# A change to a kernel

A Trainium2 kernel in raw Bass. Each change is traced through the code before it is run; then its result is given, and at the end why.

## The inputs

From the reference program:

~~~python
D_MODEL = 2048
BATCH = 1
SEQ = 256
DEPTH = 2
HEAD_DIM = 128
N_HEADS = D_MODEL // HEAD_DIM
A_Q_HEADS = N_HEADS // 2
A_KV_HEADS = A_Q_HEADS // 4
A_HALF_WINDOW = 128
B_HEADS = N_HEADS - A_Q_HEADS
B_CONFIGS = ((128, 1), (512, 4), (2048, 16))
C_HEADS = N_HEADS
GRID_W = 64
NA_KH = 8
NA_KW = 16
RMS_EPS = 1e-5
NEG = -1e30
A_Q_COLS = A_Q_HEADS * HEAD_DIM
A_KV_COLS = A_KV_HEADS * HEAD_DIM
B_COLS = B_HEADS * HEAD_DIM
AB_WIDTH = A_Q_COLS + B_COLS
AB_SPLITS = (A_Q_COLS,
             A_Q_COLS + A_KV_COLS,
             A_Q_COLS + 2 * A_KV_COLS,
             A_Q_COLS + 2 * A_KV_COLS + B_COLS,
             A_Q_COLS + 2 * A_KV_COLS + 2 * B_COLS,
             A_Q_COLS + 2 * A_KV_COLS + 3 * B_COLS)
AB_IN_COLS = A_Q_COLS + 2 * A_KV_COLS + 3 * B_COLS + AB_WIDTH
C_WIDTH = C_HEADS * HEAD_DIM
C_IN_COLS = 4 * C_WIDTH
DEPTH_2 = 1
POOL_WINDOWS = (2, 4, 8, 16)
POOL_GROUPS = 4
POOL_GROUP_DIM = D_MODEL // 16
GDN_HEAD_DIM = 128
GDN_CONV = 4
def setup_inputs(seed=0):
    out = dict(first_inputs(seed))
    for name, value in second_inputs(seed + 1).items():
        if name != "x":
            out[name + "_2"] = value
    return out
def setup_inputs(seed=0):
    import zlib
    import numpy as np
    out = dict(_drawn_inputs(seed))
    spreads = {}
    factors = {'ln_ab': 7.675,
     'sink_a': 4.877,
     'ln_c': 8.0,
     'rpb_c': 4.262,
     'norm1_w_2': 3.823,
     'pool_b_2': 64.0,
     'gdn_norm_w_2': 23.605,
     'lru_conv_b_2': 10.573,
     'lru_ba_2': 200.0,
     'lru_bx_2': 198.16,
     'norm2_w_2': 12.386,
     'final_norm_w_2': 22.687,
     'pool_scale_2': 7.782}
    for name, (base, spread) in spreads.items():
        noise = np.random.default_rng([zlib.crc32(name.encode()), seed]).standard_normal(out[name].shape)
        drawn = base * np.exp(spread * noise) if base else spread * noise
        out[name] = __import__('jax').numpy.asarray(drawn.astype(out[name].dtype))
    for name, factor in factors.items():
        out[name] = (out[name] * factor).astype(out[name].dtype)
    return out
~~~

## The kernel

This version passes the check below. Parts that the changes do not touch are left out, as marked.

~~~python
from contextlib import ExitStack
import concourse.bass as bass
from concourse import mybir
F32, FR = mybir.dt.float32, mybir.dt.float32r
ALU, ACT, AX_X = mybir.AluOpType, mybir.ActivationFunctionType, mybir.AxisListType.X
P = 128
S = 256
D = 2048
NT = S // P
NK = D // P
PANEL = 512
QK = 4
# ... lines 13 to 53 left out
PR_GDN_CONV = PR1
# ... lines 55 to 59 left out
M_LEVEL, M_NAT, M_T, M_LE, M_GT, M_ONES, M_POOLW = 0, 7, 8, 9, 10, 11, 12
class Chain:
    def __init__(self, eng, sem):
        self.eng, self.sem, self.n = eng, sem, 0
# ... lines 64 to 68 left out
    def link(self, ins):
        self.then(ins)
        self.wait()
def program(nc, a):
    ctx = ExitStack()
    with ctx:
        def sb(name, shape, dt=F32):
            return ctx.enter_context(nc.sbuf_tensor(name, shape, dt))
        def sem(name):
            return ctx.enter_context(nc.semaphore(name))
        resid = sb("resid", [P, NT, D])
        act_x = sb("act_x", [P, NK, 2, S], FR)
        act_hi, act_lo = act_x[:, :, 0, :], act_x[:, :, 1, :]
        raw = sb("raw", [P, 4, QK, PANEL])
        w_hi = sb("w_hi", [P, 2, QK, PANEL], FR)
        w_lo = sb("w_lo", [P, 2, QK, PANEL], FR)
        work = sb("work", [P, 28, S])
        ident = sb("ident", [P, P])
        params = sb("params", [P, -(-PR_END // 16) * 16])
        sinks = sb("sinks", [P, HEADS])
        small = sb("small", [P, 256])
        gates = sb("gates", [P, 176])
        ones = sb("ones", [P, P])
        token_scale = sb("token_scale", [P, S])
        scale_diag = sb("scale_diag", [P, NT, P])
        squared = sb("squared", [P, NT, PANEL])
        apart = sb("apart", [P, APART])
        with nc.sbuf_tensor("proj", [P, 64, S], F32) as proj:
            pass
        ff_gate = sb("ff_gate", [P, NK, S])
        ff_x = sb("ff_x", [P, NK, 2, S], FR)
        ff_hi, ff_lo = ff_x[:, :, 0, :], ff_x[:, :, 1, :]
        acc = ctx.enter_context(nc.psum_tensor("acc", [P, 2, 2 * PANEL], F32))
        aux = ctx.enter_context(nc.psum_tensor("aux", [P, 4, PANEL], F32))
        rpb_rows = a["rpb_rows"]
        x_landed = [sem(f"x_landed{i}") for i in range(4)]
        xt_landed = [sem(f"xt_landed{i}") for i in range(4)]
        piece_landed = [sem(f"piece_landed{i}") for i in range(5)]
        x_begun_landed = sem("x_begun_landed")
        begun_hi, begun_lo, begun_x_hi, begun_x_lo = (sem(n) for n in ("begun_hi", "begun_lo", "begun_x_hi", "begun_x_lo"))
        const_landed, sinks_landed, ident_landed = sem("const_landed"), sem("sinks_landed"), sem("ident_landed")
        raw_landed = [sem(f"raw_landed{c}") for c in range(4)]
        hi_ready, lo_ready, w_used = sem("hi_ready"), sem("lo_ready"), sem("w_used")
        low_copied, summed, evacuated = sem("low_copied"), sem("summed"), sem("evacuated")
# ... lines 113 to 119 stand in the diff
        z_ready = sem("z_ready")
        v_turned, v_ready = sem("v_turned"), sem("v_ready")
        scores_ready, biased, neg_max, probs_exp = sem("scores_ready"), sem("biased"), sem("neg_max"), sem("probs_exp")
        probs_ready, probs_turned, probs_out = sem("probs_ready"), sem("probs_turned"), sem("probs_out")
        o_ready, o_out, gated, y_hi, y_lo = (sem(n) for n in ("o_ready", "o_out", "gated", "y_hi", "y_lo"))
        bias_landed = [sem(f"bias_landed{b}") for b in range(2)]
        rpb_landed = [sem(f"rpb_landed{b}") for b in range(2)]
        rpb_spread, bias_masked, mask_landed = sem("rpb_spread"), sem("bias_masked"), sem("mask_landed")
        lnf_landed, mid_landed = sem("lnf_landed"), sem("mid_landed")
        act_chain, dve_chain, pool_chain = sem("act_chain"), sem("dve_chain"), sem("pool_chain")
        out_ready, out_left, stored = sem("out_ready"), sem("out_left"), sem("stored")
        half_done, last_added, last_gain, last_squares, last_var, last_std, last_rstd = (
            sem(n) for n in ("half_done", "last_added", "last_gain", "last_squares", "last_var", "last_std", "last_rstd"))
        conv_begun, conv_done, silu_done = sem("conv_begun"), sem("conv_done"), sem("silu_done")
        lru_pre, lru_sig, lru_ab, lru_m2, lru_mult, lru_gelu, lru_y = (
            sem(n) for n in ("lru_pre", "lru_sig", "lru_ab", "lru_m2", "lru_mult", "lru_gelu", "lru_y"))
        pool_d, pool_mm, pool_y = sem("pool_d"), sem("pool_mm"), sem("pool_y")
        gates_mm, gates_x, gates_exp, gates_w, gates_ln, gates_g, gates_cum, gates_ready = (
            sem(n) for n in ("gates_mm", "gates_x", "gates_exp", "gates_w", "gates_ln", "gates_g", "gates_cum",
                             "gates_ready"))
# ... lines 140 to 147 stand in the diff
            sem(n) for n in ("level_masked", "x_init", "x_turned", "x_copied",
                             "x_next", "w1_ready", "w1_out", "z_ready_inv"))
        x_back_mm, x_back, x_even = sem("x_back_mm"), sem("x_back"), sem("x_even")
        u_mm, u_out, carry_mm, rhs_ready = sem("u_mm"), sem("u_out"), sem("carry_mm"), sem("rhs_ready")
        go_ready, go_sq, go_eps, go_root, go_scaled, go_turned, go_y = (
            sem(n) for n in ("go_ready", "go_sq", "go_eps", "go_root", "go_scaled", "go_turned", "go_y"))
        mid_hi, gdn_split = sem("mid_hi"), sem("gdn_split")
        gw_high, gw_low, gates_out, gates_turned = (
            sem(n) for n in ("gw_high", "gw_low", "gates_out", "gates_turned"))
        ff_conv, ff_gelu, ff_scaled, ff_val, ff_split, final_landed = (
            sem(n) for n in ("ff_conv", "ff_gelu", "ff_scaled", "ff_val", "ff_split", "final_landed"))
        T = lambda b: work[:, 2 * b:2 * b + 2, :]
        E = lambda b: work[:, 4 + 2 * b:6 + 2 * b, :]
        PT = lambda b: work[:, 8 + 2 * b:10 + 2 * b, :]
        AB_K = lambda n: 16 + n // 4 if n < 8 else n + 12 if n < 12 else n + 16
        AB_V = lambda n: 18 + n // 4 if n < 8 else n + 16 if n < 12 else n + 20
        key_tile = lambda layer, n: n + 16 if layer else AB_K(n)
        value_tile = lambda layer, n: n + 32 if layer else AB_V(n)
        needs = lambda layer, n: AT_C + 3 * (n // 4) + 3 if layer else AB_NEEDS[n // 4]
        Vn = lambda b: work[:, 20 + b, :].rearrange("p (k d) -> p k d", k=NT)
        bias = lambda b: work[:, 22 + 2 * b:24 + 2 * b, :]
        cmask = work[:, 26:28, :]
        flat_work, flat_aux = work[:].rearrange("p a s -> p (a s)"), aux[:].rearrange("p a s -> p (a s)")
        def windows(flat, tile):
            at, skip = (tile * S, 0) if tile == 0 else (tile * S - 192, 192)
            return flat[:, at:at + 2 * (S + KEYS_AT)].rearrange("p (t s) -> p t s", t=NT)[:, :, skip:skip + KEYS]
        window = lambda t: slice(t * KEYS_AT, t * KEYS_AT + KEYS)
        keys_of = lambda layer, t: window(t) if layer else slice(0, S)
        by_column = lambda v: v.rearrange("p (r c) -> p c r", r=GRID_H)
        in_columns = lambda v: v.rearrange("p (c r) -> p c r", r=GRID_H)
        from_columns = lambda v: v.rearrange("p a (c r) -> p a r c", r=GRID_H)
        in_rows = lambda v: v.rearrange("p a (r c) -> p a r c", r=GRID_H)
        ss, var, std, rstd = small[:, 0:2], small[:, 2:4], small[:, 4:6], small[:, 6:8]
        parts = gates[:, 156:164].rearrange("p (t i) -> p t i", t=NT)
        parts_f = gates[:, 164:172].rearrange("p (t i) -> p t i", t=NT)
        ss_f, two_var, two_std, two_rstd = small[:, 20:22], small[:, 8:12], small[:, 12:16], small[:, 16:20]
# ... lines 184 to 197 left out
        scaled_tokens = lambda n: token_scale[:].unsqueeze(1).broadcast_to([P, n, S])
# ... lines 199 to 209 left out
        const = lambda i: consts[:, i, :]
# ... lines 211 to 224 left out
        decay_rows = lambda h: wblocks(26 + h % 2, 2)
# ... lines 226 to 228 left out
        g_log, g_beta, g_cum, g_ncum = (by_tile(gates[:, 108 + 12 * i:120 + 12 * i]) for i in range(4))
# ... lines 230 to 260 left out
        place = const(M_PLACE)[:, 0:BASE]
# ... lines 262 to 280 left out
        def _(sp):
# ... lines 282 to 332 left out
            sp.dma_start(ident[:], a["ident"]).then_inc(ident_landed, 16)
# ... lines 334 to 394 left out
        def _(act):
# ... lines 396 to 449 left out
            def root(k):
                act.wait_ge(var_ready, k + 1)
                out, in_ = (two_std, two_var) if k == 2 else (std, var)
# ... lines 453 to 472 left out
            def high_of_x(k, i, gain, x_hi):
                act.wait_ge(turned, 4 * k + i - 3)
                for j in range(4):
# ... lines 476 to 479 left out
                    ins = copy(out, x, scale=params[:, gain + kb:gain + kb + 1])
# ... lines 481 to 551 left out
            def mixers(p, c):
# ... lines 553 to 564 left out
                if (p, c) == (1, 3):
                    act.wait_ge(gates_w, 1)
                    f(g_q, g_w, ACT.Ln)
                    for t in range(NT):
                        ins = f(g_beta[:, t, :], bank[:, t, 6:12], ACT.Sigmoid, scale=two_rstd[:, 2 + t:3 + t])
# ... lines 570 to 577 left out
                if (p, c) == (4, 0):
                    act.wait_ge(lru_sig, LRU_B)
                    act.wait_ge(gates_ready, 1)
                    for b in range(LRU_B):
                        f(proj[:, CONV0 + 12 + b, :], proj[:, CONV0 + b, :], ACT.Exp, scale=c_neg[:, b:b + 1])
                if (p, c) == (4, 1):
                    act.wait_ge(pool_mm, 1)
                    for b in range(LRU_B):
                        ins = f(work[:, b, :], proj[:, CONV0 + b, :], ACT.Tanh, scale=c_pos[:, b:b + 1])
# ... lines 587 to 594 left out
                for n in (2, 3) if at == 22 else (at - 20,) if 20 <= at < 38 and at != 23 else ():
                    if c == 0:
                        act.wait_ge(evacuated, 2 * (AT_IN2 + p))
                    copy(proj[:, CONV0 + n, :], proj[:, Q0 + n, :],
                         scale=params[:, PR_GDN_CONV + 54 + n:PR_GDN_CONV + 54 + n + 1]).then_inc(conv_begun, 1)
# ... lines 600 to 612 left out
                if p >= 7 and c == 1:
                    act.wait_ge(decay_arg, p - 6)
                    for h in (2 * (p - 7), 2 * (p - 7) + 1):
# ... lines 616 to 619 left out
                        for t in range(NT):
                            ins = f(gB[:, 2 * h + t, :], gB[:, 2 * h + t, :], ACT.Exp, bias=g_cum[:, t, h:h + 1])
                    ins.then_inc(decay_exp, 1)
            def middle():
# ... lines 624 to 634 left out
                def beta_values(g):
                    act.wait_ge(gv_turned, g + 1)
                    act.wait_ge(beta_ready, 1)
                    for m in range(4 * g, 4 * g + 4):
                        ins = copy(bV[:, m, :], v_bank(g)[:, (m % 4) * P:(m % 4 + 1) * P],
                                   scale=g_beta1[:, m % 2, m // 2:m // 2 + 1])
# ... lines 641 to 684 left out
            def ffn():
# ... lines 686 to 710 left out
                def last_panels(gp):
# ... lines 712 to 723 left out
                    for t in range(NT):
# ... lines 725 to 729 left out
                        nc.scalar.activation(std[:, t:t + 1], parts[:, t, N_OUT - 1:N_OUT], ACT.Sqrt,
                                             bias=var[:, t:t + 1], scale=1.0 / D).then_inc(last_std, 1)
                        act.wait_ge(last_rstd, t + 1)
                        copy(resid[:, t, LEFT], x_f[:, t, LEFT], scale=rstd[:, t:t + 1]).then_inc(out_left, 1)
# ... lines 734 to 741 left out
            def first_high(i):
                act.wait_ge(xt_landed[i], 16)
                for kb in range(4 * i, 4 * i + 4):
                    ins = copy(act_hi[:, kb, :], xt[:, kb, :], scale=first_gain[:, kb:kb + 1])
# ... lines 746 to 750 left out
            nc.scalar.activation(std, ones[:, 0:NT], ACT.Sqrt).then_inc(chain.sem, 1)
            chain.n += 1
            for k in range(QK):
                act.wait_ge(*((x_begun_landed, 16) if k == 0 else (xt_landed[0], 16)))
                copy(act_hi[:, k, :], xt[:, k, :], scale=first_gain[:, k:k + 1]
# ... lines 756 to 820 left out
        def _(dve):
            chain = Chain(dve, dve_chain)
            tt = nc.vector.tensor_tensor
            ts = nc.vector.tensor_scalar
# ... lines 825 to 840 left out
                    else:
                        split(gp + 1, c - 2)
                    if between:
                        between(c)
            def out_panel(gp, out, between=None, last=False, begun=0, before=None):
                for c in range(4):
                    if before:
                        before(c)
                    if c == 3 and out:
                        dve.wait_ge(w_used, 4 * gp + 4)
                        out()
                    if c < begun:
                        pass
                    elif c < 2:
                        split(gp, c + 2)
                    elif not last:
                        split(gp + 1, c - 2)
                    if between:
                        between(c)
            def to_tokens(tile, bank):
                for t in range(NT):
                    ins = ts(proj[:, tile:tile + 4, t * P:(t + 1) * P], by_head(bank, t), rstd[:, t:t + 1], None, ALU.mult)
                ins.then_inc(evacuated, 2)
            def to_tile(tile, h, n, flip=0):
                out = proj[:, tile + 2 * h:tile + 2 * h + 2, :]
                dve.wait_ge(low_copied, 2 * n + h + 1)
                tt(out, halves(h ^ flip)[:, :, 0, :], out, ALU.add).then_inc(summed, 1)
                dve.wait_ge(summed, 2 * n + h + 1)
                tt(out, out, scaled_tokens(2), ALU.mult).then_inc(evacuated, 1)
            def add_resid(i, parity):
                cols = resid[:, :, bass.ds(i * PANEL, PANEL)]
                tt(cols, cols, acc[:, parity, :].rearrange("p (t n) -> p t n", t=NT), ALU.add).then_inc(evacuated, 2)
            def variance(k, eps):
                dve.wait_ge(squares, 4 * k + 4)
                chain.link(nc.vector.tensor_reduce(ss, parts, AX_X, ALU.add))
# ... lines 876 to 891 stand in the diff
                if k == 1:
                    out, row = in_columns(out), by_column(row)
                nc.vector.tensor_copy(out, row).then_inc(scale_out, 1)
                dve.wait_ge(scale_out, k + 1)
            def first_out(k, tile, n, flip=0):
                def out(h):
                    if h == 0:
                        scale_row(k)
                    to_tile(tile, h, n, flip)
                return out
            def sum_and_gain(gp0, gain, landed):
                def after(i, parity):
                    add_resid(i, parity)
                    if isinstance(i, int) and i == 0:
                        dve.wait_ge(landed, 16)
                    dve.wait_ge(evacuated, 2 * (gp0 + i + 1))
                    cols = bass.ds(i * PANEL, PANEL)
                    tt(x_f[:, :, cols], resid[:, :, cols], gain[:, cols].unsqueeze(1).broadcast_to([P, NT, PANEL]),
                       ALU.mult).then_inc(x_f_ready, 1)
                return after
            def two_norms(k):
                dve.wait_ge(squares, 4 * k + 4)
                dve.wait_ge(squares_of_f, 4)
                nc.vector.tensor_reduce(ss_f, parts_f, AX_X, ALU.add)
                chain.link(nc.vector.tensor_reduce(ss, parts, AX_X, ALU.add))
                chain.link(ts(two_var[:, 0:2], ss, 1.0 / D, 1e-5, ALU.mult, ALU.add))
# ... lines 918 to 925 stand in the diff
                    kb = 4 * i + j
                    out, hi = x_lo[:, kb, :], x_hi[:, kb, :].bitcast(F32)
                    x = aux[:, 2 * (i % 2) + j // 2, (j % 2) * S:(j % 2 + 1) * S]
                    if k == 1:
                        out, hi, x = in_columns(out), in_columns(hi), by_column(x)
                    ins = stt(out, x, params[:, gain + kb:gain + kb + 1], hi, ALU.mult, ALU.subtract)
                ins.then_inc(lo_act, 1)
            def out_panels(k, gp0, out, gain, x_hi, x_lo, paired_up=False, begun=0):
                for i in range(1 if paired_up else 0, N_OUT):
                    def before(c):
                        if c == 1 and i == 1 and paired_up:
                            dve.wait_ge(w_used, 4 * (gp0 + 1) + 2)
                            out(0)
                    def between(c):
                        if c == 2 and i > 0:
                            low_of_x(k, i - 1, gain, x_hi, x_lo)
                    out_panel(gp0 + i, lambda: out(i), between, begun=0 if i else begun, before=before)
                low_of_x(k, N_OUT - 1, gain, x_hi, x_lo)
            def v_out():
                dve.wait_ge(v_turned, 1)
                nc.vector.tensor_copy(work[:, 20:22, :], aux[:, 2, :].rearrange("p (h s) -> p h s", h=2)
                                      ).then_inc(v_ready, 1)
            def bias_and_max(layer, n, b):
                n0 = HEADS * layer
                dve.wait_ge(scores_ready, n0 + n + 1)
                if layer == 0:
                    dve.wait_ge(bias_landed[b], 16 * (n // 2 + 1))
                else:
                    dve.wait_ge(bias_masked, n + 1)
                if not (isinstance(n, int) and n < 2 and layer == 0):
                    dve.wait_ge(probs_exp, n0 + n - 1)
                scores, s, bias_ = T(b), aux[:, b, :].rearrange("p (t s) -> p t s", t=NT), bias(b)
                if layer == 1:
                    scores, s, bias_ = (windows(flat_work, 2 * b), windows(flat_aux, 2 * b),
# ... lines 960 to 963 left out
                if layer == 0:
                    ins = ts(nm(b), mx(b), sinks[:, bass.ds(n, 1)], -1.0, ALU.max, ALU.mult)
                else:
                    ins = ts(nm(b), mx(b), -1.0, None, ALU.mult)
                ins.then_inc(neg_max, 1)
            def normalise(layer, n, b):
                dve.wait_ge(probs_exp, HEADS * layer + n + 1)
                if layer == 0:
                    chain.link(tt(den(b), rs(b), es(b), ALU.add))
                    chain.link(nc.vector.reciprocal(rden(b), den(b)))
                else:
                    chain.link(nc.vector.reciprocal(rden(b), rs(b)))
                for t in range(NT):
                    probs = E(b)[:, t, keys_of(layer, t)]
                    ins = ts(probs, probs, rden(b)[:, t:t + 1], None, ALU.mult)
# ... lines 979 to 1028 left out
            def conv_rows(outs, ins_, taps, biases, n_taps, begun=0):
                for j in range(begun, n_taps):
                    for out, x, tap, bias_ in zip(outs, ins_, taps, biases):
                        w = tap(n_taps - 1 - j)
                        if j == 0 and bias_ is not None:
                            ins = ts(out, x, w, bias_, ALU.mult, ALU.add)
                        elif j == 0:
                            ins = ts(out, x, w, None, ALU.mult)
# ... lines 1037 to 1050 left out
            def mixers(p, c):
# ... lines 1052 to 1055 left out
                if (p, c) == (0, 0):
                    for t in range(NT):
                        ins = ts(resid[:, t, :], x_f[:, t, :], two_rstd[:, t:t + 1], None, ALU.mult)
                    ins.then_inc(resid_normed, 1)
                    dve.wait_ge(resid_normed, 1)
                if (p, c) == (0, 1):
                    tt(fold_gates, ident[0:24, 0:12], ident[0:24, 12:24], ALU.add)
                    dve.wait_ge(gw_high, 1)
                    tt(gw_lo, gate_w, gw_hi.bitcast(F32), ALU.subtract).then_inc(gw_low, 1)
                if (p, c) == (1, 1):
                    dve.wait_ge(gates_turned, 1)
                    ab = aux[:, 0, 2 * P:2 * P + 24].rearrange("p (t n) -> p t n", t=NT)
                    for t in range(NT):
                        stt(g_x[:, 6 * t:6 * t + 6], ab[:, t, 0:6], two_rstd[:, 2 + t:3 + t], dt_bias, ALU.mult, ALU.add)
                    chain.link(ts(g_x[:, 12:18], params[:, PR_LAM:PR_LAM + LRU_B], -1.0, None, ALU.mult))
                    chain.link(stt(g_eq, g_x, -1.0, g_x, ALU.mult, ALU.max))
                    ts(g_u, g_eq, -1.0, None, ALU.mult).then_inc(gates_x, 1)
                if (p, c) == (1, 2):
                    dve.wait_ge(gates_exp, 1)
                    chain.link(ts(g_w, g_u, 1.0, None, ALU.add))
                    chain.link(ts(g_eq, g_w, 1.0, None, ALU.is_equal))
                    stt(g_rc, g_w, -1.0, g_eq, ALU.add, ALU.add).then_inc(gates_w, 1)
                    dve.wait_ge(gates_w, 1)
                    chain.link(nc.vector.reciprocal(g_rc, g_rc))
                if (p, c) == (1, 3):
# ... lines 1081 to 1086 left out
                    for t in range(NT):
                        ins = stt(g_log[:, t, :], g_x[:, 6 * t:6 * t + 6], -1.0, exp_a_log, ALU.mult, ALU.mult)
                    ins.then_inc(gates_g, 1)
                    ts(c_neg, g_x[:, 12:18], -8.0, None, ALU.mult)
                    ts(c_pos, g_x[:, 12:18], 8.0, None, ALU.mult)
                if (p, c) == (2, 2):
                    dve.wait_ge(gates_cum, 1)
                    nc.vector.tensor_copy(g_cum, by_tile(aux[:, 0, 64:76]))
                    ts(g_ncum, by_tile(aux[:, 0, 64:76]), -1.0, None, ALU.mult)
                    nc.vector.tensor_copy(g_rest, aux[:, 0, 80:86]).then_inc(gates_ready, 1)
                if (p, c) == (2, 1):
                    dve.wait_ge(pool_mm, 1)
                    for g in range(POOL_G):
                        ins = ts(proj[:, U0 + g, :], aux[:, 2 + g // 2, (g % 2) * S:(g % 2 + 1) * S],
                                 params[:, PR_PB + g:PR_PB + g + 1], params[:, PR_PS + g:PR_PS + g + 1],
                                 ALU.add, ALU.mult)
                    ins.then_inc(pool_y, 1)
                if 8 <= at < 8 + LRU_B:
                    conv_lru(at - 8)
                if (p, c) == (4, 2):
                    dve.wait_ge(lru_ab, 1)
                    chain.link(tt(m2, lru_a, lru_a, ALU.mult))
                    stt(m2, m2, 1.0, work[:, 0:LRU_B, :], ALU.add, ALU.mult).then_inc(lru_m2, 1)
                if (p, c) == (4, 3):
                    chain.link(tt(i_in, i_in, xc, ALU.mult))
                if (p, c) == (5, 0):
                    dve.wait_ge(lru_mult, 1)
                    chain.link(nc.vector.memset(m2[:, :, 0:1], 1.0))
                    chain.link(tt(i_in, i_in, m2, ALU.mult))
                if (p, c) == (5, 1):
                    for b in range(LRU_B):
                        ins = nc.vector.tensor_tensor_scan(proj[:, SPARE0 + b, :], lru_a[:, b, :], i_in[:, b, :],
                                                           0.0, ALU.mult, ALU.add)
                    chain.link(ins)
                if (p, c) == (5, 3):
                    dve.wait_ge(lru_gelu, 1)
                    tt(m2, xc, gr, ALU.mult).then_inc(lru_y, 1)
                if p >= 7 and c == 0:
                    dve.wait_ge(decay_cum, p - 6)
                    for h in (2 * (p - 7), 2 * (p - 7) + 1):
                        cum = lambda t: aux[:, 0, (h % 2) * S + t * P:(h % 2) * S + (t + 1) * P]
                        tt(gram(h)[:, 0, :], cum(0), const(M_T), ALU.add)
                        tt(gram(h)[:, 2, :], cum(1), const(M_T), ALU.add)
# ... lines 1130 to 1144 stand in the diff
                    chain.link(nc.vector.tensor_reduce(inv_norm(x), turned_squares, AX_X, ALU.add))
                    ts(inv_norm(x), inv_norm(x), 1e-6, None, ALU.add).then_inc(ss_eps, 1)
                if p >= 7 and c == 1:
                    x = p - 7
                    dve.wait_ge(ss_root, x + 1)
                    chain.link(nc.vector.reciprocal(inv_norm(x), inv_norm(x)))
                    if x == 1:
                        chain.link(ts(inv_q, inv_q, SCALE, None, ALU.mult))
                        chain.link(tt(inv_q2, inv_q, inv_q, ALU.mult))
                        chain.link(ts(inv_q2, inv_q2, 1.0 / P, None, ALU.mult))
                    if x == 2:
                        chain.link(tt(g_beta1, g_beta, inv_k, ALU.mult))
                        chain.link(tt(g_beta2, g_beta1, inv_k, ALU.mult))
                        ts(g_nbeta, g_beta2, -1.0, None, ALU.mult).then_inc(beta_ready, 1)
                if 20 <= at < 38 and at != 23:
                    conv_qkv(at - 20)
                if at == 22:
                    conv_qkv(3)
            def middle():
                four = lambda v, g: v[:, 4 * g:4 * g + 4, :]
                bank4 = lambda v: v.rearrange("p (a b) -> p a b", a=4)
                def masked_gram(h):
                    dve.wait_ge(gram_ready, h + 1)
                    dots = aux[:, 2 + h % 2, :].rearrange("p (a b) -> p a b", a=4)
                    chain.link(tt(gram(h)[:, 3, :], dots[:, 3, :], gram(h)[:, 1, :], ALU.mult))
                    tt(gram(h)[:, 0:3, :], dots[:, 0:3, :], gram(h)[:, 0:3, :], ALU.mult)
                    for t in range(NT):
                        ins = stt(gB[:, 2 * h + t, :], aux[:, h % 2, S + t * P:S + (t + 1) * P],
                                  g_beta2[:, t, h:h + 1], gB[:, 2 * h + t, :], ALU.mult, ALU.mult)
                    ins.then_inc(gram_masked, 1)
                def pack(g):
                    dve.wait_ge(pack_masked, g + 1)
                    nc.vector.tensor_reduce(b_rows[:, 4 * g:4 * g + 4, :], four(gBm, g).rearrange(
                        "p m (b j) -> p m j b", j=BASE), AX_X, ALU.add).then_inc(packed_rows, 1)
                def invert_blocks():
                    for k in range(BASE - 1, 0, -1):
# ... lines 1181 to 1183 left out
                        chain.link(tt(less, spread(k)[:, :, 0:k], x_rows_inv[:, :, k:k + 1].broadcast_to([P, 12, k]),
                                      ALU.mult))
                        chain.link(tt(x_rows_inv[:, :, 0:k], x_rows_inv[:, :, 0:k], less, ALU.subtract))
                def unpack(g):
                    tt(four(gX, g).rearrange("p m (b j) -> p m b j", j=BASE),
                       x_rows_inv[:, 4 * g:4 * g + 4, :].unsqueeze(2).broadcast_to([P, 4, P // BASE, BASE]),
                       const(M_BLOCK).rearrange("p (b j) -> p b j", j=BASE).unsqueeze(1).broadcast_to(
                           [P, 4, P // BASE, BASE]), ALU.mult).then_inc(x_init, 1)
                dve.wait_ge(decay_exp, 3)
                for h in range(GDN_H):
                    masked_gram(h)
                chain.link(nc.vector.tensor_copy(x_rows_inv, place.unsqueeze(1).broadcast_to([P, 12, BASE])))
# ... lines 1196 to 1253 left out
                chain.link(nc.vector.reciprocal(go_norm, go_norm))
                chain.link(tt(go_norm, go_norm, inv_q, ALU.mult))
                for j in range(3):
                    tt(four(gW1, j), bank4(aux[:, j, :]),
                       go_norm[:, 4 * j:4 * j + 4].unsqueeze(2).broadcast_to([P, 4, P]), ALU.mult).then_inc(go_scaled, 1)
# ... lines 1259 to 1348 left out
            nc.vector.memset(ones[:], 1.0).then_inc(ones_ready, 1)
# ... lines 1350 to 1396 left out
            def scales_by_column(c):
                if c == 2:
                    rows = token_scale[:].rearrange("p (t n) -> p t n", t=NT)
                    chain.link(tt(scale_diag[:], rows, ident[:].unsqueeze(1).broadcast_to([P, NT, P]), ALU.mult))
                    chain.link(nc.vector.tensor_reduce(rstd, scale_diag[:], AX_X, ALU.add))
# ... lines 1402 to 1429 left out
            ts(var, ss, 1.0 / D, 1e-6, ALU.mult, ALU.add).then_inc(last_var, 1)
            for t in range(NT):
# ... lines 1432 to 1438 left out
                nc.vector.reciprocal(rstd[:, one], std[:, one]).then_inc(last_rstd, 1)
                dve.wait_ge(last_rstd, t + 1)
                dve.wait_ge(last_gain, t + 1)
                for piece in PIECES:
                    ts(resid[:, t, piece], x_f[:, t, piece], rstd[:, one], None, ALU.mult).then_inc(out_ready, 1)
        @block.gpsimd
        def _(pool):
# ... lines 1446 to 1473 left out
            for k in range(1, BASE):
                tt(select[:, k, :], const(M_BLOCK), place[:, k:k + 1].broadcast_to([P, P]), mul)
            def pack_mask(g):
                pool.wait_ge(gram_masked, 2 * g + 2)
                tt(gBm[:, 4 * g:4 * g + 4, :], gB[:, 4 * g:4 * g + 4, :],
                   const(M_BELOW).unsqueeze(1).broadcast_to([P, 4, P]), mul).then_inc(pack_masked, 1)
# ... lines 1480 to 1492 left out
            for r in range(FIRST_ROUND, 5):
                for g in range(3):
# ... lines 1495 to 1499 left out
                    tt(packed(four(gB_odd), r), even(four(gB), r),
                       even(consts[:, M_LEVEL + 1 + r:M_LEVEL + 2 + r, :].broadcast_to([P, 4, P]), r), mul
# ... lines 1502 to 1504 left out
            for g in range(3):
                pool.wait_ge(w1_ready, 3 * (4 - FIRST_ROUND) + g + 1)
                tt(gB_odd[:, 4 * g:4 * g + 4, :], gB[:, 4 * g:4 * g + 4, upper],
                   const(M_LEVEL + 6)[:, upper].unsqueeze(1).broadcast_to([P, 4, P // 2]), mul).then_inc(level_masked, 1)
# ... lines 1509 to 1517 left out
        def _(pe):
# ... lines 1519 to 1645 left out
                        ins.then_inc(w_used, 1)
            def last_panel(gp):
                pe.wait_ge(evacuated, 2 * gp - 2)
                for t in range(NT):
                    out = acc[:, 1, t * PANEL:(t + 1) * PANEL]
                    for c in range(4):
                        if t == 0:
                            pe.wait_ge(hi_ready, 4 * gp + c + 1)
                            pe.wait_ge(lo_ready, 4 * gp + c + 1)
                        high, low = (late(2 * c), late(2 * c + 1)) if c < 2 else (w_hi[:, c - 2], w_lo[:, c - 2])
                        for k in range(QK):
                            x = lambda v: v[:, 4 * c + k, t * P:(t + 1) * P]
                            mm(out, x(act_hi), high[:, k, :], start=(c == 0 and k == 0), stop=False)
                            mm(out, x(act_hi), low[:, k, :], start=False, stop=False)
                            ins = mm(out, x(act_lo), high[:, k, :], start=False, stop=(c == 3 and k == QK - 1))
                    ins.then_inc(half_done, 1)
            def turn(k, i, rows):
                if i >= 2:
                    pe.wait_ge(lo_act, 4 * k + i - 1)
                for j in range(4):
                    for t in range(NT):
                        ins = nc.tensor.transpose(aux[:, 2 * (i % 2) + j // 2, (j % 2) * S + t * P:(j % 2) * S + (t + 1) * P],
                                                  rows[:, t, (4 * i + j) * P:(4 * i + j + 1) * P], ident[:])
                ins.then_inc(turned, 1)
            def turn_summed(k, gp0, i):
                if k == 2:
                    pe.wait_ge(x_f_ready, i + 1)
                    turn(k, i, x_f)
                else:
                    pe.wait_ge(evacuated, 2 * (gp0 + i + 1))
                    turn(k, i, resid)
            def turning(k, gp0):
                def between(i, c):
                    if i > 0 and c == 2:
# ... lines 1680 to 1688 stand in the diff
            def turn_params():
                pe.wait_ge(ident_landed, 16)
                pe.wait_ge(const_landed, 16 * 3)
                at = 0
                for i in range(3):
                    n = a[f"rows{i}"].shape[0]
                    nc.tensor.transpose(aux[:, 2, at:at + n], work[0:n, i, 0:P], ident[0:n, 0:n]
                                        ).then_inc(params_turned, 1)
                    at += n
            def first_of(k, gp0=0):
                def ready(quarter):
                    if k > 0:
                        pe.wait_ge(lo_act, 4 * k + quarter + 1)
                def within(c):
                    if k in (1, 3) and c == 0:
                        turn_summed(k, gp0, 3)
                def amid(c):
                    if k == 2 and c == 0:
                        turn_summed(k, gp0, 3)
                    if k == 0 and c == 2:
                        turn_params()
                    if c == (2 if k == 2 else 1):
                        spread_scale(k)
                return {"ready": ready, "within": within, "amid": amid, "after_out": True}
            def turn_v_and_scores(layer, n, b):
                n0 = HEADS * layer
                pe.wait_ge(evacuated, 2 * needs(layer, n))
                q, k = proj[:, n, :], proj[:, key_tile(layer, n), :]
                early = lambda m: isinstance(n, int) and n < m and layer == 0
                if turned_v(layer, n):
                    for at in range(2 * NT):
                        v = proj[:, AB_V(4 * (at // NT)), :]
                        ins = nc.tensor.transpose(aux[:, 2, at * P:(at + 1) * P],
                                                  v[:, at % NT * P:(at % NT + 1) * P], ident[:])
# ... lines 1723 to 1730 left out
            def turn_probs(layer, n, b):
# ... lines 1732 to 1735 left out
                for t in range(NT):
                    for k in range(NT):
                        ins = nc.tensor.transpose(aux[:, 3, k * S + t * P:k * S + (t + 1) * P],
                                                  E(b)[:, t, k * P:(k + 1) * P], ident[:])
# ... lines 1740 to 1799 left out
            def mixers(p, c):
# ... lines 1801 to 1810 left out
                    for t in range(NT):
                        ins = mm(aux[:, 0, S + 12 * t:S + 12 * t + 12], gates_t[:, t * P:(t + 1) * P], fold_gates,
                                 start=True, stop=True)
                    ins.then_inc(gates_turned, 1)
                if (p, c) == (2, 1):
                    pe.wait_ge(gates_g, 1)
                    mm(aux[:, 0, 64:76], const(M_LE), gates[:, 108:120], start=True, stop=True)
                    mm(aux[:, 0, 80:86], const(M_GT), gates[:, 108:114], start=True, stop=True
                       ).then_inc(gates_cum, 1)
                if (p, c) == (2, 0):
                    pe.wait_ge(pool_d, 1)
                    for g, d in enumerate((pool_a[:, 0, :], pool_b[:, 0, :], pool_a[:, 2, :], pool_b[:, 2, :])):
                        ins = mm(aux[:, 2 + g // 2, (g % 2) * S:(g % 2 + 1) * S], const(M_POOLW + g), d,
                                 start=True, stop=True)
                    ins.then_inc(pool_mm, 1)
                b = 4 * p + c - 10
                if 0 <= b < LRU_B:
                    pe.wait_ge(conv_done, b + 1)
                    if b == 1:
                        pe.wait_ge(pool_y, 1)
                    if b >= 2:
                        pe.wait_ge(lru_sig, b - 1)
                    bank = aux[:, 1 + b % 2, :]
                    mm(bank[:, 0:S], lru_w[:, b, :], proj[:, SPARE0 + b, :], start=True, stop=True)
                    mm(bank[:, S:2 * S], lru_w[:, LRU_B + b, :], proj[:, SPARE0 + b, :], start=True, stop=True
                       ).then_inc(lru_pre, 1)
                if 6 <= p < 9 and c == 2:
                    x = p - 6
                    pe.wait_ge(sq_ready, x + 1)
                    if x == 0:
                        pe.wait_ge(lru_sig, LRU_B)
                    else:
                        pe.wait_ge(ss_eps, x)
                    for i in range(8):
                        ins = nc.tensor.transpose(turned_squares[:, i, :],
# ... lines 1846 to 1859 stand in the diff
                pe.wait_ge(decay_exp, 3)
                for h in range(GDN_H):
                    q, k = proj[:, CONV0 + h, :], proj[:, CONV0 + 6 + h, :]
                    if h >= 2:
                        pe.wait_ge(gram_masked, h - 1)
                    low, high = aux[:, h % 2, :], aux[:, 2 + h % 2, :]
                    for t in range(NT):
                        kt = k[:, t * P:(t + 1) * P]
                        mm(low[:, S + t * P:S + (t + 1) * P], kt, kt, start=True, stop=True)
                    mm(high[:, 0:S], k[:, 0:P], q, start=True, stop=True)
                    mm(high[:, S:S + P], k[:, P:S], q[:, P:S], start=True, stop=True)
                    mm(high[:, S + P:2 * S], k[:, 0:P], k[:, P:S], start=True, stop=True).then_inc(gram_ready, 1)
                def turn_inverse(g):
                    pe.wait_ge(x_init, g + 1)
                    for i in range(4):
                        ins = nc.tensor.transpose(x_bank(g)[:, i * P:(i + 1) * P], gX[:, 4 * g + i, :], ident[:])
                    ins.then_inc(x_turned, 1)
                def turn_values(g):
                    for m in range(4 * g, 4 * g + 4):
                        ins = nc.tensor.transpose(v_bank(g)[:, (m % 4) * P:(m % 4 + 1) * P],
                                                  proj[:, CONV0 + 12 + m // 2, (m % 2) * P:(m % 2 + 1) * P], ident[:])
                    ins.then_inc(gv_turned, 1)
                def spread_rows(ks):
                    for k in ks:
                        ins = mm(spread(k), select[:, k, :], b_rows, start=True, stop=True)
                    ins.then_inc(rows_spread, 1)
                pe.wait_ge(evacuated, 2 * AT_OUT2 - 1)
                out_parts(0, 0, 4)
                pe.wait_ge(silu_done, 4)
                pe.wait_ge(gram_masked, GDN_H)
                turn_values(0)
                turn_values(1)
                out_parts(0, 4, 6)
                pe.wait_ge(packed_rows, 3)
                spread_rows((BASE - 1, BASE - 2))
# ... lines 1895 to 1903 left out
                def better(r):
# ... lines 1905 to 1915 left out
                    for g in range(3):
                        pe.wait_ge(x_even, n + g + 1)
                        for q in (2 * g, 2 * g + 1):
                            ins = nc.tensor.transpose(two(back_pairs(g))[:, q % 2, :], flat_pair(gX_even, q), ident[:])
# ... lines 1920 to 1928 left out
                def last_better():
                    n = 3 * (5 - FIRST_ROUND)
                    for g in range(3):
# ... lines 1932 to 1938 left out
                        for i in range(4):
                            ins = nc.tensor.transpose(half_bank(g)[upper, i, upper], gXT[upper, 4 * g + i, upper],
                                                      ident[upper, upper])
# ... lines 1942 to 1979 left out
                for j in range(3):
                    pe.wait_ge(go_scaled, j + 1)
                    for i in range(4):
                        ins = nc.tensor.transpose(norm_bank(j)[:, i * P:(i + 1) * P], gW1[:, 4 * j + i, :], ident[:])
# ... lines 1984 to 2015 left out
def shape_constants():
# ... lines 2017 to 2037 left out
    mid = [*level, nat, nat.T, q[:, None] <= q[None, :], q[:, None] > q[None, :], np.ones((P, P))]
    counts = np.stack([1.0 / np.minimum(t + 1, w) for w in (2, 4, 8, 16)])
    return {
        "ident": np.eye(P, dtype=np.float32),
# ... lines 2042 to 2044 left out
        "counts": np.ascontiguousarray(np.broadcast_to(counts, (P, POOL_G, S)), dtype=np.float32),
# ... lines 2046 to 2082 left out
~~~

## The check

Each version is built for the chip and then run in the instruction-level simulator with its race detector on. The run must end, and the outputs must be finite and agree with the reference within bounds. A version can fail by a data race, a semaphore race, a deadlock, NaN or inf, wrong values, a read of memory that it has not written, or a refusal by the build. The simulator fills memory that was never written with NaN and refuses most reads of bytes that still belong to an earlier tile.

## Change 1, to the kernel above

~~~diff
--- before.py
+++ after.py
@@ -113,7 +113,7 @@
         resid_normed = sem("resid_normed")
         squares, squares_of_f, x_f_ready = (sem(n) for n in ("squares", "squares_of_f", "x_f_ready"))
         var_ready, std_ready = sem("var_ready"), sem("std_ready")
-        scale_diag_ready, scale_mm, scale_out = sem("scale_diag_ready"), sem("scale_mm"), sem("scale_out")
+        token_scale_ready, scale_mm, scale_out = sem("token_scale_ready"), sem("scale_mm"), sem("scale_out")
         turned, hi_act, lo_act = sem("turned"), sem("hi_act"), sem("lo_act")
         ones_ready = sem("ones_ready")
         params_turned, params_ready = sem("params_turned"), sem("params_ready")
@@ -140,8 +140,8 @@
         sq_ready, ss_ready, ss_eps, ss_root, beta_ready = (
             sem(n) for n in ("sq_ready", "ss_ready", "ss_eps", "ss_root", "beta_ready"))
         gv_turned, gv_ready = sem("gv_turned"), sem("gv_ready")
-        decay_in, decay_cum, decay_arg, decay_exp, gram_ready, gram_masked = (
-            sem(n) for n in ("decay_in", "decay_cum", "decay_arg", "decay_exp", "gram_ready", "gram_masked"))
+        decay_cum, decay_arg, decay_exp, gram_ready, gram_masked = (
+            sem(n) for n in ("decay_cum", "decay_arg", "decay_exp", "gram_ready", "gram_masked"))
         pack_masked, packed_rows, rows_spread, pool_split = (
             sem(n) for n in ("pack_masked", "packed_rows", "rows_spread", "pool_split"))
         level_masked, x_init, x_turned, x_copied, x_next, w1_ready, w1_out, z_ready_inv = (
@@ -876,16 +876,13 @@
                 ts(var, ss, 1.0 / D, eps, ALU.mult, ALU.add).then_inc(var_ready, 1)
             def inverse_root(k):
                 dve.wait_ge(std_ready, k + 1)
-                chain.link(nc.vector.reciprocal(rstd, std))
+                if k > 0:
+                    dve.wait_ge(scale_mm, k)
+                nc.vector.reciprocal(rstd, std).then_inc(token_scale_ready, 1)
+                dve.wait_ge(token_scale_ready, k + 1)
             def token_norm(k, eps):
                 variance(k, eps)
                 inverse_root(k)
-                diagonal(k, rstd)
-            def diagonal(k, scale):
-                if k > 0:
-                    dve.wait_ge(scale_mm, k)
-                tt(scale_diag[:], ident[:].unsqueeze(1).broadcast_to([P, NT, P]),
-                   scale.unsqueeze(2).broadcast_to([P, NT, P]), ALU.mult).then_inc(scale_diag_ready, 1)
             def scale_row(k):
                 dve.wait_ge(scale_mm, k + 1)
                 out, row = token_scale[:], aux[:, 1, 0:S]
@@ -918,8 +915,9 @@
                 chain.link(ts(var, two_var[:, 0:2], 1e-6, None, ALU.mult))
                 stt(two_var[:, 2:4], ss_f, 1.0 / D, var, ALU.mult, ALU.add).then_inc(var_ready, 1)
                 dve.wait_ge(std_ready, k + 1)
-                chain.link(nc.vector.reciprocal(two_rstd, two_std))
-                diagonal(k, two_rstd[:, 2:4])
+                dve.wait_ge(scale_mm, k)
+                nc.vector.reciprocal(two_rstd, two_std).then_inc(token_scale_ready, 1)
+                dve.wait_ge(token_scale_ready, k + 1)
             def low_of_x(k, i, gain, x_hi, x_lo):
                 dve.wait_ge(hi_act, 4 * k + i + 1)
                 for j in range(4):
@@ -1130,15 +1128,6 @@
                         for t in range(NT):
                             ins = stt(gB[:, 2 * h + t, :], cum(t), -1.0, const(M_NAT), ALU.mult, ALU.add)
                     ins.then_inc(decay_arg, 1)
-                if 6 <= p < 9 and c == 1:
-                    if p == 6:
-                        dve.wait_ge(pool_mm, 1)
-                    else:
-                        dve.wait_ge(decay_cum, p - 6)
-                    for h in (2 * (p - 6), 2 * (p - 6) + 1):
-                        for t in range(NT):
-                            ins = ts(decay_rows(h)[:, t, :], const(M_LE), g_log[:, t, h:h + 1], None, ALU.mult)
-                    ins.then_inc(decay_in, 1)
                 if 6 <= p < 9 and c == 3:
                     x = p - 6
                     dve.wait_ge(ss_ready, x + 1)
@@ -1680,9 +1669,12 @@
                         turn_summed(k, gp0, i - 1)
                 return between
             def spread_scale(k):
-                pe.wait_ge(scale_diag_ready, k + 1)
-                mm(aux[:, 1, 0:S], ones[:], scale_diag[:].rearrange("p t n -> p (t n)"), start=True, stop=True
-                   ).then_inc(scale_mm, 1)
+                pe.wait_ge(token_scale_ready, k + 1)
+                scale = two_rstd[:, 2:4] if k == 2 else rstd
+                for t in range(NT):
+                    ins = nc.tensor.transpose(aux[:, 1, t * P:(t + 1) * P],
+                                              scale[:, t:t + 1].broadcast_to([P, P]), ident[:])
+                ins.then_inc(scale_mm, 1)
             def warm_up(n):
                 for i in range(n):
                     mm(acc[:, 0, 0:P], ones[:], ones[:], start=True, stop=True)
@@ -1846,14 +1838,15 @@
                                                   work[:, 12 + i // 2, (i % 2) * P:(i % 2 + 1) * P], ident[:])
                     ins.then_inc(ss_ready, 1)
                 if 6 <= p < 9 and c == 3:
-                    pe.wait_ge(decay_in, p - 5)
+                    x = p - 6
                     if p == 6:
                         pe.wait_ge(gates_ready, 1)
                     else:
                         pe.wait_ge(decay_exp, p - 6)
                     for i in range(4):
-                        ins = mm(aux[:, 0, i * P:(i + 1) * P], const(M_ONES), decay_rows(i // 2)[:, i % 2, :],
-                                 start=True, stop=True)
+                        h = 2 * x + i // 2
+                        ins = nc.tensor.transpose(aux[:, 0, i * P:(i + 1) * P],
+                                                  g_cum[:, i % 2, h:h + 1].broadcast_to([P, P]), ident[:])
                     ins.then_inc(decay_cum, 1)
             def middle():
                 pe.wait_ge(silu_done, 3)
~~~

### Trace

**1. Hunks, in order.**
- Semaphores: `scale_diag_ready` becomes `token_scale_ready`; `decay_in` goes.
- `inverse_root`, `token_norm`: the reciprocal into `rstd` (small 6:8) increments `token_scale_ready`. `diagonal`, which wrote `scale_diag`, goes. The wait on `scale_mm` moves ahead of the reciprocal.
- `two_norms`: the same for `two_rstd` (small 16:20), k = 2.
- DVE `mixers`: the block at p = 6..8, c = 1 goes, with its waits on `pool_mm` and `decay_cum` and its writes of `decay_rows` (wblocks 26, 27).
- PE `spread_scale`: one matmul into aux bank 1, columns 0:256, becomes two transposes of a broadcast column.
- PE `mixers`, p = 6..8, c = 3: four matmuls into aux bank 0 become four transposes of `g_cum` columns (gates 132:144). The wait on `decay_in` goes.

**2. Value of `spread_scale`.** Before, ones.T times diag(scale) put scale[j] in column j on every partition. Now in[p, f] = scale[p, t], and a transpose gives out[f, p] = scale[p, t]. For t = 0 this fills columns 0:128, for t = 1 columns 128:256, on all 128 partitions. That is the layout `scale_row` reads through `aux[:, 1, 0:S]`. For k = 2 the source is `two_rstd[:, 2:4]`, the slice formerly passed to `diagonal`; otherwise it is `rstd`. The values are equal.

**3. Legality.** Input, identity and output are all F32. The output is in PSUM, 128 columns inside one bank. The input is in SBUF, dim 0 steps one partition, and the later dim has step 0 and count 128. The Trainium skill's SBUF page restricts dim 0 only and lets later dims be element steps. Does a second transpose in bank 1 damage the first? The PSUM page says clearing touches bits and not data, and nothing accumulates here. Columns 0:128 survive.

**4. Is `ident` present for k = 0?** In `first_of`, `spread_scale(0)` runs in `amid(1)`, while `turn_params`, with `pe.wait_ge(ident_landed, 16)`, runs in `amid(2)`. So the printed PE wait comes too late, and this is a serious suspicion. The old `diagonal(0, rstd)` read `ident` on DVE, however, as the last call of `token_norm`. Nothing printed in `variance(0)`, `inverse_root(0)` or `diagonal(0)` waits for the load directly. In the passing code the order must therefore come from before `token_norm(0)` or through `squares` or `std_ready`. All of those still precede the new reciprocal, whose increment PE awaits in `pe.wait_ge(token_scale_ready, k + 1)`. The exact DVE wait is left out, but no hunk removes one, so the landing reaches PE transitively. A call of `diagonal` in left-out lines would now be an undefined name; none is printed.

**5. Counts of `token_scale_ready`.** There is one increment per norm: k = 0 gives 1, k = 1 gives 2, k = 2 (`two_norms`) gives 3, k = 3 gives 4. PE waits for 1, 2, 3, 4, and DVE waits for the same values after each reciprocal. All increments are on DVE and each is awaited before the next, so no other increment can meet a wait. The own wait also replaces the chain link, so DVE readers such as `to_tokens` see finished `rstd`.

**6. Overwriting a scale PE still reads.** PE now reads `rstd` itself. At k = 1 the reciprocal follows `dve.wait_ge(scale_mm, 1)`; at k = 3 it follows a wait for 3. `two_norms(2)` waits for 2. `scales_by_column` also writes `rstd`, through `tensor_reduce(rstd, scale_diag[:], ...)`. It starts from `token_scale` in column order, so it lies after `scale_row(1)`, which awaited `scale_mm` 2: the transposes of k = 1 are complete. The final `last_rstd` writes come after `scale_row(3)` likewise. `scale_diag` now serves only `scales_by_column`, which writes it and links before reading.

**7. Can the moved wait block?** `scale_mm` k comes from the previous norm's spread, which needs only `token_scale_ready` k. `scale_row(k-1)` had already awaited that same value. There is no cycle.

**8. Value of the decay rows.** Before, column j held the sum over s of [s <= j] g_log[s, t, h]. `g_cum` comes from `mm(aux[:, 0, 64:76], const(M_LE), gates[:, 108:120])`, which gives out[m, n] = sum over s <= m of g_log[s, n]. That is the same sum, within each tile, with no carry between tiles in either form. Both `g_log` and `g_cum` use `by_tile`. At p = 6, i = 0..3 gives (h, t) = (0,0), (0,1), (1,0), (1,1); p = 7 gives heads 2 and 3; p = 8 gives 4 and 5, the last of six. DVE reads `(h % 2) * S + t * P`, so head 5, tile 1 is at 384 = 3 * 128. The indices match.

**9. Who writes `g_cum` before PE reads it?** At (2,2) DVE copies `g_cum`, then `g_ncum`, then `g_rest` with `.then_inc(gates_ready, 1)`. PE at (6,3) has `pe.wait_ge(gates_ready, 1)`. The increment sits on the third instruction. The Trainium skill's VectorE page says an unheld neighbour may start before the previous one drains, but the queue is strict FIFO and two more instructions follow the copy. Its measurement finds that one intervening DVE op removes staleness. PE at p = 7 and 8 keeps the order already gained. No printed line rewrites gates 132:144, and `g_cum` must stay intact as the Exp bias through p = 9.

**10. Bank 0 without `decay_in`.** At p = 6 the earlier DVE reads of columns 64:86 end with `gates_ready`. At p = 7 PE waits `decay_exp` 1. ACT gives that after `decay_arg` 1, which DVE increments after all its bank 0 reads at (7,0). At p = 8 the value 2 covers (8,0). The LRU matmuls use banks 1 and 2. So rewriting bank 0 is ordered.

**11. Other orders carried by the removed waits.** DVE already waits for `pool_mm` at (2,1), and for the same `decay_cum` value at c = 0 of p = 7 and 8. PE's squares transposes keep `sq_ready`, `lru_sig` and `ss_eps`. `middle()` waits `decay_exp` 3, which implies `decay_arg` 3 at DVE (9,0), later than the `turned_squares` read at (8,3) and the old (8,1) block. The work tiles of `decay_rows` lose accesses only.

**12. Forecast.** Values, counts and bank reuse all close. The riskiest new access is PE's read of `ident` in `spread_scale(0)`, closed by `pe.wait_ge(token_scale_ready, k + 1)` together with the DVE order that the old `diagonal(0)` needed. The remaining doubt is in left-out lines and the broadcast transpose operand. A pass is expected.

Verdict before the run: it passes the check (chance of passing: 85 in 100).

### Result

The version passed the check.

## Why change 1 passed

A near version failed with a data race:

~~~text
RaceCondition: Single-core race (core 0)
READ(small) without proper synchronization with prior op WRITE(small) which is DVE instruction #33, but this READ is only synchronized with DVE instructions through #32.
Prior Instruction I-2839 : DVE Reciprocal wait:S[std_ready]>=1 out=[dt.float32@small_set+6:[[256, 128], [1, 2]]] in=[dt.float32@small_set+4:[[256, 128], [1, 2]]]  update:S[token_scale_ready]++1
[cut]
~~~

From that version to this one:

~~~diff
--- before.py
+++ after.py
@@ -880,4 +880,5 @@
                     dve.wait_ge(scale_mm, k)
                 nc.vector.reciprocal(rstd, std).then_inc(token_scale_ready, 1)
+                dve.wait_ge(token_scale_ready, k + 1)
             def token_norm(k, eps):
                 variance(k, eps)
~~~

The easiest place to break was the link after the reciprocal. The old `chain.link(nc.vector.reciprocal(rstd, std))` both incremented a semaphore and made DVE wait for it. The new code sends the increment to `token_scale_ready`, so the chain no longer covers this write of `small` columns 6:8. PE is covered by `pe.wait_ge(token_scale_ready, k + 1)` in `spread_scale`. DVE's own later reads, such as `rstd[:, t:t + 1]` in `to_tokens`, are covered by `dve.wait_ge(token_scale_ready, k + 1)` in `inverse_root`.

The near version lacks exactly that line. Its message names the reciprocal, DVE instruction #33, writing `small_set+6` with `update:S[token_scale_ready]++1`, and a READ synchronised only through #32. The reader is cut off; likely it is a DVE read of `rstd`. `two_norms` has the same wait after its reciprocal.

The rule that decides is in the message: a read needs synchronisation with the prior write, and DVE program order did not give it. The VectorE page of the Trainium skill agrees for the chip: the DRAIN does not make a same-engine read-after-write safe, and a `[P,1]` statistic used as the next op's scalar was read stale.

The other direction, overwriting `rstd` in `inverse_root` while PE still transposes it, is covered by `dve.wait_ge(scale_mm, k)` before the reciprocal, a value that `scale_row(k-1)` had already awaited. Removing that line is not run.

The trace in hindsight. The forecast was right. Step 5 decided it: "The own wait also replaces the chain link" is the protection whose absence the near run reports. Step 12 named the `ident` read as riskiest instead, so the sentence that mattered was given little weight. 

Steps 4, 6 and 11 leaned on left-out lines: the DVE order behind the `ident` load, the place of `scales_by_column`, and other users of the `decay_rows` tiles. The pass settles for this checker that the broadcast operand of the transposes is accepted, that `ident` is ordered before `spread_scale(0)`, and that the `g_cum` copy in step 9 is ordered before PE reads it. It does not settle how the chip treats them.

To carry over. When an increment moves from a chain helper that also waited to a semaphore meant for another engine, check that the writing engine still waits for its own result before its later reads, besides checking the new consumer's wait and the wait before the next overwrite.
